# A change to a kernel

A Trainium2 kernel in raw Bass. Each change is traced through the code before it is run; then its result is given, and at the end why.

## The inputs

From the reference program:

~~~python
D_MODEL = 1024
BATCH = 1
SEQ = 256
DEPTH = 2
HEAD_DIM = 64
DIFF_HEADS = 4
FOX_HEADS = 8
DIFF_QK_WIDTH = 2 * DIFF_HEADS * HEAD_DIM
DIFF_V_WIDTH = DIFF_HEADS * 2 * HEAD_DIM
FOX_WIDTH = FOX_HEADS * HEAD_DIM
ROT_DIM = HEAD_DIM // 4
ROPE_THETA = 500000.0
Q_BLOCK = 128
N_GROUPS = 4
EXPERTS_PER_GROUP = 8
EXPERT_FF = 512
TOP_K_INNER = 2
EPS = 1e-6
SPLIT_SIZES = (DIFF_QK_WIDTH, DIFF_QK_WIDTH, DIFF_V_WIDTH, FOX_WIDTH, FOX_WIDTH, FOX_WIDTH, FOX_HEADS, 2 * D_MODEL)
IN_COLS = sum(SPLIT_SIZES)
kernel_name = "hybrid_diffattn_fox_hmoe_block"
_drawn_inputs = setup_inputs
def setup_inputs(seed: int = 0) -> dict:
    key = jax.random.key(seed)
    ks = jax.random.split(key, 26)
    f32 = jnp.float32
    L, D, d = DEPTH, D_MODEL, HEAD_DIM
    G, E, F = N_GROUPS, EXPERTS_PER_GROUP, EXPERT_FF
    def nrm(k, shape, scale):
        return jax.random.normal(k, shape, f32) * scale
    def gain(k, shape):
        return 1.0 + 0.05 * jax.random.normal(k, shape, f32)
    return {
        "x": jax.random.normal(ks[0], (BATCH, SEQ, D), f32),
        "positions": jnp.broadcast_to(jnp.arange(SEQ, dtype=jnp.int32), (BATCH, SEQ)),
        "ln1_g": gain(ks[1], (L, D)),
        "w_in": nrm(ks[2], (L, D, IN_COLS), D ** -0.5),
        "b_forget": 2.0 + 0.5 * jax.random.normal(ks[3], (L, FOX_HEADS), f32),
        "q_norm_diff_g": gain(ks[4], (L, d)),
        "k_norm_diff_g": gain(ks[5], (L, d)),
        "lam_q1": nrm(ks[6], (L, d), 0.1),
        "lam_k1": nrm(ks[7], (L, d), 0.1),
        "lam_q2": nrm(ks[8], (L, d), 0.1),
        "lam_k2": nrm(ks[9], (L, d), 0.1),
        "subln_g": gain(ks[10], (L, 2 * d)),
        "q_norm_fox_g": gain(ks[11], (L, d)),
        "k_norm_fox_g": gain(ks[12], (L, d)),
        "w_diff_out": nrm(ks[13], (L, DIFF_V_WIDTH, D), DIFF_V_WIDTH ** -0.5),
        "w_fox_out": nrm(ks[14], (L, FOX_WIDTH, D), FOX_WIDTH ** -0.5),
        "w_o": nrm(ks[15], (L, D, D), D ** -0.5),
        "ln2_g": gain(ks[16], (L, D)),
        "w_router_group": nrm(ks[17], (L, D, G), D ** -0.5),
        "b_router_group": nrm(ks[18], (L, G), 0.01),
        "w_router_expert": nrm(ks[19], (L, D, G * E), D ** -0.5),
        "b_router_expert": nrm(ks[20], (L, G * E), 0.01),
        "w_exp_gate": nrm(ks[21], (L, G, E, D, F), D ** -0.5),
        "w_exp_up": nrm(ks[22], (L, G, E, D, F), D ** -0.5),
        "w_exp_down": nrm(ks[23], (L, G, E, F, D), F ** -0.5),
    }
def setup_inputs(seed=0):
    import zlib
    import numpy as np
    out = dict(_drawn_inputs(seed))
    spreads = {}
    factors = {'lam_q2': 2.729, 'b_router_group': 3.937, 'b_router_expert': 3.041}
    for name, (base, spread) in spreads.items():
        noise = np.random.default_rng([zlib.crc32(name.encode()), seed]).standard_normal(out[name].shape)
        drawn = base * np.exp(spread * noise) if base else spread * noise
        out[name] = __import__('jax').numpy.asarray(drawn.astype(out[name].dtype))
    for name, factor in factors.items():
        out[name] = (out[name] * factor).astype(out[name].dtype)
    return out
~~~

## The kernel

This version passes the check below. Parts that the changes do not touch are left out, as marked.

~~~python
import math
from contextlib import ExitStack
import numpy as np
import concourse.bass as bass
from concourse import mybir
ALU = mybir.AluOpType
ACT = mybir.ActivationFunctionType
F32 = mybir.dt.float32
F32R = mybir.dt.float32r
I32 = mybir.dt.int32
AX = mybir.AxisListType
P = 128
D = 1024
T = 256
TT = T // P
L = 2
HD = 64
KD = D // P
DIFF = 4
FOX = 8
MAPS = 2 * DIFF + FOX
# ... lines 22 to 26 left out
G, EG = 4, 8
E = G * EG
FF = 512
KF = FF // P
NP = E // 2
CAP = 64
SCALE = HD ** -0.5
NEG = -1.0e30
SLOTS = 6
CHUNK = 4096
FZ = 6 * 512
AUG = HD + 2
FRONT = 14
DIFF_OUT, FOX_OUT, W_O = 10, 11, 12
SLOT_OF = [(n + 2) % 3 for n in range(FRONT)]
# ... lines 42 to 49 stand in the diff
STATS = [1, 1] + 4 * [TT * 8] + [TT * DIFF] + [1, 1]
NORM1, QK0, SUBLN, NORM2 = 0, 2, 6, 7
def last_unit(s):
    if s < 0 or s >= MAPS:
        return None
    if s < 2 * DIFF:
        return s // 2 if s % 2 else None
# ... lines 57 to 64 stand in the diff
                 lam_k2, subln_g, q_norm_fox_g, k_norm_fox_g, w_diff_out, w_fox_out, w_o, ln2_g, w_router_group,
                 b_router_group, w_router_expert, b_router_expert, w_exp_gate, w_exp_up, w_exp_down, out):
    with ExitStack() as ctx:
        def sb(name, shape, dt=F32):
            return ctx.enter_context(nc.sbuf_tensor(name, shape, dt))
        def sem(name):
            return ctx.enter_context(nc.semaphore(name))
        def sb_and_split(name, shape):
            at = -(-nc.sbuf_base // 32) * 32
            return sb(name, shape), nc.alloc_sbuf_tensor_at(name + "_split", shape, F32R, offset=at)
        ring, ring_split = sb_and_split("ring", [P, SLOTS, CHUNK])
        xr = sb("xr", [P, TT, D])
# ... lines 77 to 89 stand in the diff
                      for i in range(2)]
        merged_lo, merged_hi = gT_split[:, 0:KD, :], gT_split[:, KD:2 * KD, :]
        rows = qkf[:, 0:4 * 3 * P].rearrange("p (b n) -> p b n", b=4)
        dT = qkT[:, 0:4 * 2 * T].rearrange("p (b k t) -> p b k t", b=4, k=2)
# ... lines 94 to 99 stand in the diff
        act_gate = carve(1024, FF)
        hid = carve(1536, FF)
        hidT = carve(2048, FF).rearrange("p (f s) -> p f s", f=KF)
# ... lines 103 to 106 left out
        over_hid = gT[:, 0:4, :]
        over_act = gT[:, 4:8, :]
# ... lines 109 to 114 left out
        rank_w = sb("rank_w", [P, EG])
# ... lines 116 to 145 left out
        neg_max = sb("neg_max", [P, MAPS, 2])
        row_sum = sb("row_sum", [P, MAPS, 2])
        row_inv = sb("row_inv", [P, MAPS, 2])
        lg = sb("lg", [P, TT, G + E])
        r1 = sb("r1", [P, TT, 4])
# ... lines 151 to 156 stand in the diff
        gsel = sb("gsel", [P, TT, EG, G])
        chosen = sb("chosen", [P, TT, G, EG])
        gate = sb("gate", [P, TT, E])
        gate_over = sb("gate_over", [P, TT, E])
        place = sb("place", [P, TT, E])
# ... lines 162 to 164 left out
        ps = ctx.enter_context(nc.psum_tensor("ps", [P, 8, 512], F32))
        slot_full = [sem(f"slot_full{i}") for i in range(SLOTS)]
        angles_in, rows_in, x_loaded, params_in = sem("angles_in"), sem("rows_in"), sem("x_loaded"), sem("params_in")
        late_in = sem("late_in")
        w_hi, w_lo = sem("w_hi"), sem("w_lo")
        fz_w_hi, fz_w_lo = sem("fz_w_hi"), sem("fz_w_lo")
        consts_made, gains_psum, gains_sb = sem("consts_made"), sem("gains_psum"), sem("gains_sb")
        lam_sums, lam_exp, angles_ready, sincos_ready = sem("lam_sums"), sem("lam_exp"), sem("angles_ready"), sem("sincos_ready")
        meansq_ready, rstd_ready = sem("meansq_ready"), sem("rstd_ready")
        hn_ready, hT_psum, hT_act, hT_dve = sem("hn_ready"), sem("hT_psum"), sem("hT_act"), sem("hT_dve")
        h_hi_ready, h_lo_ready = sem("h_hi_ready"), sem("h_lo_ready")
        fz_psum, fz_bent, fz_ln, logf_ready = sem("fz_psum"), sem("fz_bent"), sem("fz_ln"), sem("logf_ready")
        logfT_psum, logf_sb, cum_psum = sem("logfT_psum"), sem("logf_sb"), sem("cum_psum")
        CUM = T + TT * FOX
        tok_psum, tok_sb, qk_ready = sem("tok_psum"), sem("tok_sb"), sem("qk_ready")
        qkT_psum, dT_sb, fT_sb = sem("qkT_psum"), sem("dT_sb"), sem("fT_sb")
        s_psum, max_ready, exp_done, p_ready = sem("s_psum"), sem("max_ready"), sem("exp_done"), sem("p_ready")
        pT_psum, pT_sb, pv_psum, pv_sb = sem("pT_psum"), sem("pT_sb"), sem("pv_psum"), sem("pv_sb")
        subln_ready = sem("subln_ready")
        gz_psum, gz_sb = sem("gz_psum"), sem("gz_sb")
        headT_psum, head_hi_ready, head_lo_ready = sem("headT_psum"), sem("head_hi_ready"), sem("head_lo_ready")
        y_psum, sum_ready, merged_hi_ready, merged_lo_ready, wo_psum = (sem("y_psum"), sem("sum_ready"),
                                                                       sem("merged_hi_ready"), sem("merged_lo_ready"), sem("wo_psum"))
        logits_psum, centred, route_exp, chosen_ready, pos_psum = sem("logits_psum"), sem("centred"), sem("route_exp"), sem("chosen_ready"), sem("pos_psum")
        pick_ready, gather_psum, gather_sb = sem("pick_ready"), sem("gather_psum"), sem("gather_sb")
        gu_psum, silu_done, hid_ready = sem("gu_psum"), sem("silu_done"), sem("hid_ready")
        down_psum, down_sb = sem("down_psum"), sem("down_sb")
        hidT_psum, hidT_sb = sem("hidT_psum"), sem("hidT_sb")
        pg_ready, spread_psum, spread_sb = sem("pg_ready"), sem("spread_psum"), sem("spread_sb")
        comb_psum, comb_added = sem("comb_psum"), sem("comb_added")
        ov_loaded, ov_gu, ov_silu, ov_hid, ov_down, ov_added = (sem("ov_loaded"), sem("ov_gu"), sem("ov_silu"),
# ... lines 196 to 208 stand in the diff
            return memory[:, s, :].rearrange("p (c n) -> p c n", c=KF)
        def part_of(memory, s, q, n):
            return memory[:, s, CHUNK // QUARTERS * q:CHUNK // QUARTERS * (q + n)]
        def front_used(l, n):
# ... lines 213 to 215 left out
                return gz_psum, l * 16 + 4 * (n - 5)
            if n < W_O:
# ... lines 218 to 224 stand in the diff
        @block.sync
        def _(sp):
            cols = [0, 512, 3 * 512, 4 * 512, 2 * 512, 5 * 512] + [FZ + FOX + 512 * j for j in range(4)]
            def load(dst, src, landed):
                sp.dma_start(dst, src).then_inc(landed, 16)
            def to_all(a):
                flat = a.rearrange("l n -> (l n)").unsqueeze(0)
                return flat.broadcast_to([P, flat.shape[1]]).rearrange("p (l n) -> p l n", l=L)
# ... lines 233 to 255 left out
            def front(l, first):
                for n in range(FRONT):
                    held = [m for m in range(n) if SLOT_OF[m] == SLOT_OF[n]]
                    if held:
                        sp.wait_ge(*front_used(l, held[-1]))
                    elif not first:
                        sp.wait_ge(*pair_used(l * NP - 1, PAIR_SLOT.index(SLOT_OF[n])))
                    dst = by_k(SLOT_OF[n])
                    if n < 10:
                        src = of_layer(w_in, l)[:, :, cols[n]:cols[n] + 512].rearrange("a (c p) n -> p (a c) n", p=P)
                    elif n < W_O:
                        dst = by_f(SLOT_OF[n])
                        src = of_layer([w_diff_out, w_fox_out][n - 10], l).rearrange("a (c p) n -> p (a c) n", p=P)
                    else:
                        h = 512 * (n - W_O)
                        src = of_layer(w_o, l)[:, :, h:h + 512].rearrange("a (c p) n -> p (a c) n", p=P)
                    sp.dma_start(dst, src).then_inc(slot_full[SLOT_OF[n]], 16)
                    if first and n == 0:
                        later_params()
                    if first and n == 2:
# ... lines 276 to 290 stand in the diff
                most = sp.value_load(flags[0:1, 0:1], min_val=0, max_val=T)
                before = sp.value_load(flags[0:1, 1:2], min_val=0, max_val=L)
                with sp.If(most > CAP):
                    def load_expert(e):
                        for i in range(3):
                            w = [w_exp_gate, w_exp_up, w_exp_down][i]
                            src = w[bass.ds(l * E + e, 1)].rearrange("a (c p) n -> p (a c) n", p=P)
                            sp.dma_start(by_k(i) if i < 2 else by_f(i), src).then_inc(ov_loaded, 16)
                    sp.wait_ge(down_psum, l * (2 * NP) + 2 * NP)
                    load_expert(0)
                    with sp.Fori(1, E) as e:
                        sp.wait_ge(ov_down, before * (4 * E) + 4 * e)
                        load_expert(e)
                    sp.wait_ge(ov_down, before * (4 * E) + 4 * E)
                    sp.sem_inc(ov_passed, 1)
# ... lines 306 to 311 left out
            sp.wait_ge(x_final, 1)
            sp.dma_start(out.rearrange("b (t p) d -> p (b t) d", p=P), xr[:, :, :]).then_inc(out_stored, 16)
            sp.wait_ge(out_stored, 16)
# ... lines 315 to 347 left out
        def _(act):
# ... lines 349 to 355 left out
            with act.Fori(0, L) as l:
                def split_hi(n, q, quarters):
                    if q == 0:
                        act.wait_ge(*front_full(l, n))
                        before = [m for m in range(n) if HI_SLOT[m] == HI_SLOT[n]]
                        if before:
                            act.wait_ge(*front_used(l, before[-1]))
                        elif n == W_O:
                            act.wait_ge(*front_used(l, 9))
                    act.activation(part_of(ring_split, HI_SLOT[n], q, quarters), part_of(ring, SLOT_OF[n], q, quarters),
                                   ACT.Copy).then_inc(w_hi, quarters)
# ... lines 367 to 379 left out
                split_hi(1, 2, 2)
                for j in range(6):
                    for t in range(TT):
                        act.wait_ge(tok_psum, l * 12 + 2 * j + t + 1)
                        src = ps[:, t, :]
                        if j < 2:
                            dst = qk_diff[:, j, t, :]
                        elif j < 4:
                            dst, src = qk_fox[:, j - 2, t, :, 0:HD], src.rearrange("p (m d) -> p m d", m=8)
# ... lines 389 to 397 stand in the diff
                        act.activation(fz_e[:, :], fz_e[:, :], ACT.Ln, bias=1.0).then_inc(fz_ln, 1)
                for m in range(FOX):
                    act.wait_ge(qkT_psum, l * 12 + 4 + m + 1)
                    act.activation(fT[0:AUG, m, :, :].rearrange("p k t -> p (k t)"), ps[0:AUG, 4 + m % 4, :],
                                   ACT.Copy).then_inc(fT_sb, 1)
                for s in range(MAPS + 2):
                    if s < MAPS:
                        buf = rows[:, s % 4, :]
                        act.wait_ge(max_ready, l * MAPS + s + 1)
# ... lines 407 to 411 left out
                        act.activation(gT[:, s, :], ps[:, s % 2, 0:T], ACT.Tanh, scale=0.5).then_inc(gz_sb, 1)
                    if s == MAPS:
# ... lines 414 to 418 left out
                    if u is not None:
                        act.wait_ge(pT_psum, l * UNITS + u + 1)
                        if u >= 2:
# ... lines 422 to 430 stand in the diff
                    act.activation(head_hi[:, 2 * b:2 * b + 2, :].rearrange("p c t -> p (c t)"), ps[:, 4 + b, :],
                                   ACT.Copy).then_inc(head_hi_ready, 1)
                split_hi(W_O, 2, 2)
                for b in range(4):
                    act.wait_ge(sum_ready, l * 4 + b + 1)
                    act.activation(merged_hi[:, 2 * b:2 * b + 2, :], gT[:, 2 * b:2 * b + 2, :],
                                   ACT.Copy).then_inc(merged_hi_ready, 1)
                    if b >= 2:
                        split_hi(W_O + 1, 2 * (b - 2), 2)
# ... lines 440 to 445 left out
                act.wait_ge(centred, l + 1)
# ... lines 447 to 453 stand in the diff
                    for h in range(2):
                        act.wait_ge(down_psum, 2 * r + (h + 1))
                        act.activation(down[:, 512 * h:512 * (h + 1)], ps[:, 4 + h, :], ACT.Copy).then_inc(down_sb, 1)
                with act.Fori(0, NP) as p:
                    pair(l * NP + p)
                most = act.value_load(flags[0:1, 0:1], min_val=0, max_val=T)
                before = act.value_load(flags[0:1, 1:2], min_val=0, max_val=L)
                with act.If(most > CAP):
                    with act.Fori(0, E) as e:
                        for f in range(KF):
                            act.wait_ge(ov_gu, before * (4 * E) + 4 * e + (f + 1))
                            act.activation(over_act[:, f, :], ps[:, f, 0:T], ACT.Silu).then_inc(ov_silu, 1)
        @block.vector
        def _(dve):
# ... lines 468 to 485 left out
            parts, rest = [], 2 * math.pi
# ... lines 487 to 503 left out
            dve.tensor_reduce(lam_s[:, :, :], lam_p[:, :, :, :], AX.X, ALU.add).then_inc(lam_sums, 1)
# ... lines 505 to 516 left out
            with dve.Fori(0, L) as l:
# ... lines 518 to 524 left out
                def split_lo(n, q, quarters):
                    dve.wait_ge(w_hi, l * SPLITS + (QUARTERS * n + q + quarters))
                    dve.tensor_tensor(part_of(ring_split, SLOT_OF[n], q, quarters), part_of(ring, SLOT_OF[n], q, quarters),
                                      part_of(ring_split, HI_SLOT[n], q, quarters).bitcast(F32),
                                      ALU.subtract).then_inc(w_lo, quarters)
# ... lines 530 to 534 left out
                for b in range(4):
                    dve.wait_ge(h_hi_ready, l * 4 + b + 1)
                    for c in (2 * b, 2 * b + 1):
                        last = dve.scalar_tensor_tensor(out=h_lo[:, c, :], in0=ps[:, b, (c % 2) * T:(c % 2 + 1) * T],
                                                        scalar=gains[:, bass.ds(l * KD + c, 1)],
                                                        in1=h_hi[:, c, :].bitcast(F32), op0=ALU.mult, op1=ALU.subtract)
                    last.then_inc(h_lo_ready, 1)
                    if b == 0:
                        split_lo(0, 0, 2)
                split_lo(0, 2, 2)
                dve.wait_ge(fz_w_hi, l + 1)
                dve.tensor_tensor(w_fz_lo[:, :, :], w_fz[:, bass.ds(l, 1), :, :].rearrange("p a c n -> p (a c) n"),
# ... lines 547 to 553 stand in the diff
                    dve.tensor_scalar(fz_n[:, :], fz_z[:, :], -1.0, None, ALU.mult)
# ... lines 555 to 561 stand in the diff
                    dve.wait_ge(tok_sb, l * 12 + 2 * j + 2)
                    if j == 0:
# ... lines 564 to 566 left out
                    else:
                        heads = [qk_fox[:, j - 2, t, :, 0:HD] for t in range(TT)]
# ... lines 569 to 574 left out
                    dve.tensor_reduce(meansq[:, k, :], squares.rearrange("p (m d) -> p m d", d=HD), AX.X,
                                      ALU.add).then_inc(meansq_ready, 1)
# ... lines 577 to 584 left out
                    for t in range(TT):
                        last = dve.tensor_tensor(heads[t], heads[t], gain, ALU.mult)
                    if j < 2:
# ... lines 588 to 596 left out
                        for t in range(TT):
                            a, b = heads[t][:, :, 0:HALF], heads[t][:, :, HALF:ROT]
                            dve.tensor_tensor(a, rot[:, 0, t], rot[:, 1, t], ALU.subtract)
                            last = dve.tensor_tensor(b, rot[:, 2, t], rot[:, 3, t], ALU.add)
                    elif j == 3:
                        dve.wait_ge(cum_psum, l + 1)
                        for t in range(TT):
                            cum = ps[:, 7, CUM + FOX * t:CUM + FOX * (t + 1)]
                            dve.tensor_scalar(qk_fox[:, 0, t, :, HD], cum, 1.0 / SCALE, None, ALU.mult)
                            dve.memset(qk_fox[:, 0, t, :, HD + 1], 1.0)
                            dve.memset(qk_fox[:, 1, t, :, HD], 1.0)
# ... lines 608 to 614 stand in the diff
                                        ps[:, 7, T:T + TT * FOX]).then_inc(logf_sb, 1)
                split_lo(6, 0, 2)
                split_lo(6, 2, 2)
# ... lines 618 to 625 stand in the diff
                    if b < 2:
                        dve.scalar_tensor_tensor(out=lo, in0=ps[:, b, :], scalar=sub_gain_now[:, :],
                                                 in1=hi.bitcast(F32), op0=ALU.mult,
                                                 op1=ALU.subtract).then_inc(head_lo_ready, 1)
                    else:
                        dve.tensor_tensor(lo, ps[:, 4 + b, :], hi.bitcast(F32),
                                          ALU.subtract).then_inc(head_lo_ready, 1)
                for s in range(MAPS + 2):
                    if s < MAPS:
                        buf = rows[:, s % 4, :]
                        dve.wait_ge(s_psum, l * MAPS + s + 1)
# ... lines 637 to 646 left out
                    if u is not None:
                        dve.wait_ge(exp_done, l * MAPS + s)
                        if u < DIFF:
# ... lines 650 to 658 left out
                            for q, (a, b) in enumerate(((0, P), (P, 3 * P))):
                                last = dve.scalar_tensor_tensor(
# ... lines 661 to 678 left out
                    if s == 10:
# ... lines 680 to 684 left out
                        dve.tensor_reduce(meansq[:, SUBLN, 0:TT * DIFF],
                                          sub_squares.rearrange("p t (h d) -> p (t h) d", h=DIFF), AX.X,
                                          ALU.add).then_inc(meansq_ready, 1)
                    if s == 12:
                        dve.wait_ge(rstd_ready, l * len(STATS) + SUBLN + 1)
                        for t in range(TT):
                            o = hn[:, t, 0:512].rearrange("p (h d) -> p h d", h=DIFF)
                            sc = rstd[:, SUBLN, DIFF * t:DIFF * (t + 1)].unsqueeze(2).broadcast_to([P, DIFF, 2 * HD])
# ... lines 693 to 699 stand in the diff
                def gated(branch, b):
                    g = gT[:, KD * branch + 2 * b:KD * branch + 2 * b + 2, :].rearrange("p c t -> p (c t)")
                    dve.wait_ge(y_psum, l * KD + (4 * branch + b + 1))
                    dve.scalar_tensor_tensor(out=g, in0=g, scalar=1.0, in1=ps[:, 4 + b if branch else DIFF_BANK[b], :],
                                             op0=ALU.add, op1=ALU.mult)
                def merged_low(b):
                    dve.wait_ge(merged_hi_ready, l * 4 + b + 1)
# ... lines 707 to 714 stand in the diff
                head_low(2)
                head_low(3)
                gated(0, 3)
                split_lo(W_O, 2, 2)
                for b in range(4):
                    gated(1, b)
                    done()
                    dve.tensor_tensor(gT[:, 2 * b:2 * b + 2, :], gT[:, 2 * b:2 * b + 2, :],
                                      gT[:, KD + 2 * b:KD + 2 * b + 2, :], ALU.add).then_inc(sum_ready, 1)
# ... lines 724 to 750 left out
                for t in range(TT):
                    dve.tensor_tensor(lg[:, t, :], ps[:, 4 + t, 0:G + E],
                                      br[:, bass.ds(l, 1), :].rearrange("p a n -> p (a n)"), ALU.add)
                done()
# ... lines 755 to 764 stand in the diff
                    dve.tensor_tensor(onehot, rk[:, :, 0:n], bc(r1[:, :, 3:4], n), ALU.is_equal)
                    done()
                dve.tensor_reduce(r1[:, :, 0:1], lg[:, :, 0:G], AX.X, ALU.max)
                done()
                dve.tensor_tensor(pg[:, :, :], lg[:, :, 0:G], bc(r1[:, :, 0:1], G), ALU.subtract)
                first_of(ohg[:, :, :], lg[:, :, 0:G], r1[:, :, 0:1], G)
                for t in range(TT):
# ... lines 772 to 794 stand in the diff
                done()
                first_of(oh2[:, :, :], gsel[:, :, :, 0], r1[:, :, 2:3], EG)
                dve.tensor_tensor(oh1[:, :, :], oh1[:, :, :], oh2[:, :, :], ALU.add)
                done()
                for t in range(TT):
# ... lines 800 to 805 stand in the diff
                done()
                dve.reciprocal(r1[:, :, 2:3], r1[:, :, 2:3])
                done()
                dve.tensor_tensor(pe_[:, :, :], pe_[:, :, :], bc(r1[:, :, 2:3], EG), ALU.mult)
                done()
                dve.tensor_tensor(pe_[:, :, :], pe_[:, :, :], bc(r1[:, :, 0:1], EG), ALU.mult)
# ... lines 812 to 836 left out
                def make_pick_gate(p):
                    for t in range(TT):
                        for e in range(2):
                            last = dve.tensor_scalar(pick_gate[:, t, CAP * e:CAP * (e + 1)], slot_no[:, :],
                                                     place[:, t, bass.ds(2 * p + e, 1)],
                                                     gate[:, t, bass.ds(2 * p + e, 1)], ALU.is_equal, ALU.mult)
                    last.then_inc(pg_ready, 1)
                def gathered(r):
                    g2 = gains[:, bass.ds(l * KD + L * KD, KD)].unsqueeze(2).broadcast_to([P, KD, P])
                    for h in range(2):
                        dve.wait_ge(gather_psum, 2 * r + (h + 1))
                        cs = slice(4 * h, 4 * h + 4)
                        dve.tensor_tensor(xg[:, cs, :], ps[:, h, :].rearrange("p (c s) -> p c s", c=4), g2[:, cs, :],
# ... lines 850 to 856 stand in the diff
                    dve.tensor_copy(spread, ps[:, 3, 0:T]).then_inc(spread_sb, 1)
                def add_pair(r):
                    for g in range(4):
# ... lines 860 to 862 left out
                        dve.tensor_tensor(xh, xh, ps[:, 6 + h, :], ALU.add).then_inc(comb_added, 1)
                def pair(p, first, last):
# ... lines 865 to 873 stand in the diff
                        gathered(r + 1)
                make_pick(0)
                make_pick_gate(0)
                gathered(l * NP)
                pair(0, True, False)
                with dve.Fori(1, NP - 1) as p:
                    pair(p, False, False)
                pair(NP - 1, False, True)
# ... lines 882 to 884 left out
                with dve.If(most > CAP):
                    with dve.Fori(0, E) as e:
                        for f in range(KF):
                            dve.wait_ge(ov_silu, before * (4 * E) + 4 * e + (f + 1))
                            dve.tensor_tensor(over_hid[:, f, :], over_act[:, f, :], ps[:, f, T:2 * T],
                                              ALU.mult).then_inc(ov_hid, 1)
                        for g in range(4):
                            t, h = g // 2, g % 2
                            dve.wait_ge(ov_down, before * (4 * E) + 4 * e + (g + 1))
                            xh = xr[:, t, 512 * h:512 * (h + 1)]
                            dve.scalar_tensor_tensor(out=xh, in0=ps[:, 4 + g, :],
                                                     scalar=gate_over[:, t, bass.ds(e, 1)], in1=xh, op0=ALU.mult,
                                                     op1=ALU.add).then_inc(ov_added, 1)
# ... lines 898 to 900 left out
        def _(pe):
            mm = nc.tensor.matmul
# ... lines 903 to 919 left out
            with pe.Fori(0, L) as l:
# ... lines 921 to 931 left out
                def split_done(n, quarters):
                    pe.wait_ge(w_lo, l * SPLITS + (QUARTERS * n + quarters))
# ... lines 934 to 990 left out
                def branch(i, b):
                    heads = [(head_hi[:, 4 * i + c, :], head_lo[:, 4 * i + c, :]) for c in range(KF)]
                    bank = 4 + b if i else DIFF_BANK[b]
# ... lines 994 to 997 left out
                for s in range(MAPS + 2):
                    if s < MAPS:
                        if s < 2 * DIFF:
                            m = s // 2 + DIFF * (s % 2)
                            half = slice(HD * (m % 2), HD * (m % 2 + 1))
# ... lines 1003 to 1005 left out
                        if s >= 2:
                            pe.wait_ge(max_ready, l * MAPS + s - 1)
# ... lines 1008 to 1027 left out
                    if u is not None:
# ... lines 1029 to 1032 left out
                        else:
                            pe.wait_ge(exp_done, l * MAPS + s)
# ... lines 1035 to 1039 left out
                    if u is not None:
# ... lines 1041 to 1046 left out
                        group(ps[:, 6 + u % 2, dv:2 * dv], [(b[:, P:2 * P], val[:, 0, v0:v0 + dv]),
                                                           (b[:, 2 * P:3 * P], val[:, 1, v0:v0 + dv])]).then_inc(pv_psum, 1)
# ... lines 1049 to 1095 left out
                group(ps[:, 6, 0:E], [(tri_strict[:, :], ch[0])])
                group(ps[:, 6, E:2 * E], [(ones[:, :], ch[0]), (tri_strict[:, :], ch[1])])
                group(ps[:, 6, 2 * E:3 * E], [(ones[:, :], ch[0]), (ones[:, :], ch[1])]).then_inc(pos_psum, 1)
                def gather(r):
                    pe.wait_ge(pick_ready, r + 1)
                    for c in range(KD):
                        last = group(ps[:, c // 4, P * (c % 4):P * (c % 4 + 1)],
                                     [(hn[:, t, P * c:P * (c + 1)], pick[:, t, :]) for t in range(TT)])
# ... lines 1104 to 1127 stand in the diff
                    last_t.then_inc(hidT_psum, 1)
                    pe.wait_ge(pg_ready, r + 1)
                    for t in range(TT):
                        last_t = nc.tensor.transpose(ps[:, 3, P * t:P * (t + 1)], pick_gate[:, t, :], ident[:, :])
                    last_t.then_inc(spread_psum, 1)
# ... lines 1133 to 1144 stand in the diff
                    pe.wait_ge(down_sb, 2 * r + 2)
                    pe.wait_ge(spread_sb, r + 1)
                    for g in range(4):
                        t, h = g // 2, g % 2
                        if g >= 2:
                            pe.wait_ge(comb_added, 4 * r + (g - 1))
# ... lines 1151 to 1157 stand in the diff
                most = pe.value_load(flags[0:1, 0:1], min_val=0, max_val=T)
                before = pe.value_load(flags[0:1, 1:2], min_val=0, max_val=L)
                with pe.If(most > CAP):
                    def over(e, first):
                        n = before * (4 * E) + 4 * e
                        pe.wait_ge(ov_loaded, before * (48 * E) + 48 * e + 48)
                        for f in range(KF):
                            for i in range(2):
                                last = group(ps[:, f, T * i:T * (i + 1)],
                                             [(by_k(i)[:, c, P * f:P * (f + 1)], hT[:, c, :]) for c in range(KD)])
                            last.then_inc(ov_gu, 1)
                        pe.wait_ge(ov_hid, n + 4)
                        if first:
                            pe.wait_ge(comb_added, l * (4 * NP) + 4 * NP)
# ... lines 1172 to 1202 left out
~~~

## The check

Each version is built for the chip and then run in the instruction-level simulator with its race detector on. The run must end, and the outputs must be finite and agree with the reference within bounds. A version can fail by a data race, a semaphore race, a deadlock, NaN or inf, wrong values, a read of memory that it has not written, or a refusal by the build. The simulator fills memory that was never written with NaN and refuses most reads of bytes that still belong to an earlier tile.

## Change 1, to the kernel above

~~~diff
--- before.py
+++ after.py
@@ -42,8 +42,9 @@
 HI_SLOT = [4 + n % 2 for n in range(W_O)] + [3, 4]
 HT_SLOT = 3
 PAIR_SLOT = [1, 5, 2, 3, 0, 4]
+EXTRA = 2
 FRONT_FILLS = [SLOT_OF.count(s) for s in range(SLOTS)]
-LAYER_FILLS = [n + NP for n in FRONT_FILLS]
+LAYER_FILLS = [FRONT_FILLS[s] + NP - (s in PAIR_SLOT[:EXTRA]) for s in range(SLOTS)]
 QUARTERS = 4
 SPLITS = FRONT * QUARTERS
 DIFF_BANK = [2, 3, 0, 1]
@@ -57,8 +58,13 @@
     return DIFF + s - 2 * DIFF
 def map_of_unit(u):
     return 2 * u + 1 if u < DIFF else 2 * DIFF + u - DIFF
-HI_STEP = {4 * (n - 7) - 1 + q: (n, q) for n in range(8, W_O) for q in range(QUARTERS)}
-LO_STEP = {s + 1: part for s, part in HI_STEP.items()}
+HI_STEP = {0: (7, 0, 2), 1: (7, 2, 2)}
+LO_STEP = {}
+for _n in range(8, W_O):
+    _a = 4 * (_n - 7)
+    HI_STEP.update({_a - 1: (_n, 0, 2), _a: (_n, 2, 1), _a + 1: (_n, 3, 1)})
+    LO_STEP.update({_a: (_n, 0, 1), _a + 1: (_n, 1, 2), _a + 2: (_n, 3, 1)})
+LO_STEP.update({1: (7, 0, 2), 2: (7, 2, 2)})
 def lam_init(l):
     return 0.8 - 0.6 * math.exp(-0.3 * l)
 def hybrid_trunk(nc, x, positions, ln1_g, w_in, b_forget, q_norm_diff_g, k_norm_diff_g, lam_q1, lam_k1, lam_q2,
@@ -77,13 +83,14 @@
         hn = sb("hn", [P, TT, D])
         hT = sb("hT", [P, KD, T])
         qkd, qkd_split = sb_and_split("qkd", [P, 2 * TT * 8 * HD])
-        qkf, qkf_split = sb_and_split("qkf", [P, 2 * TT * 8 * AUG])
+        vq, vq_split = sb_and_split("vq", [P, TT * 2 * 512 + 2 * TT * 8 * AUG])
+        qkf, qkf_split = vq[:, TT * 1024:TT * 1024 + 2 * TT * 8 * AUG], vq_split[:, TT * 1024:TT * 1024 + 2 * TT * 8 * AUG]
+        val = vq[:, 0:TT * 1024].rearrange("p (t n) -> p t n", t=TT)
         qkT = sb("qkT", [P, (4 + 8) * 2 * T])
-        val = sb("val", [P, TT, 2 * 512])
         gT, gT_split = sb_and_split("gT", [P, 2 * KD, T])
         pT = sb("pT", [P, 2, 3 * P])
         qk_diff = qkd[:, :].rearrange("p (k t n) -> p k t n", k=2, t=TT)
-        qk_fox = qkf[:, :].rearrange("p (k t m a) -> p k t m a", k=2, t=TT, m=8)
+        qk_fox = qkf.rearrange("p (k t m a) -> p k t m a", k=2, t=TT, m=8)
         head_lo = qkd_split[:, :].rearrange("p (c t) -> p c t", c=8)
         head_hi = qkf_split[:, 0:8 * T].rearrange("p (c t) -> p c t", c=8)
         h_hi, h_lo = [ring_split[:, HT_SLOT, KD * T * i:KD * T * (i + 1)].rearrange("p (c t) -> p c t", c=KD)
@@ -94,6 +101,7 @@
         fT = qkT[:, 4 * 2 * T:12 * 2 * T].rearrange("p (m k t) -> p m k t", m=8, k=2)
         squares = gT[:, 0:4, :].rearrange("p a b -> p (a b)")
         sub_squares = qkd[:, 0:TT * 512].rearrange("p (t n) -> p t n", t=TT)
+        extra = [vq[:, 0:CHUNK], gT[:, :, :].rearrange("p c t -> p (c t)")]
         def carve(at, n):
             return qkT[:, at:at + n]
         xg = carve(0, 1024).rearrange("p (c s) -> p c s", c=KD)
@@ -151,6 +159,7 @@
         pg = sb("pg", [P, TT, G])
         ohg = sb("ohg", [P, TT, G])
         pe_ = sb("pe_", [P, TT, EG])
+        lg_e = sb("lg_e", [P, TT, EG])
         oh1 = sb("oh1", [P, TT, EG])
         oh2 = sb("oh2", [P, TT, EG])
         rk = sb("rk", [P, TT, EG])
@@ -196,13 +205,17 @@
                                                                sem("ov_hid"), sem("ov_down"), sem("ov_added"))
         ANGLES, ROWS, PARAMS, LATE = TT + 4, 3, 2 * L + 4, 4
         ov_passed = sem("ov_passed")
+        extra_full = [sem(f"extra_full{i}") for i in range(EXTRA)]
         x_final, out_stored = sem("x_final"), sem("out_stored")
         def front_full(l, n):
             s = SLOT_OF[n]
             return slot_full[s], (l * LAYER_FILLS[s] + SLOT_OF[:n + 1].count(s)) * 16
         def pair_full(l, p, i):
+            if i < EXTRA and isinstance(p, int) and p == 1:
+                return extra_full[i], (l + 1) * 16
             s = PAIR_SLOT[i]
-            return slot_full[s], (l * LAYER_FILLS[s] + p + (FRONT_FILLS[s] + 1)) * 16
+            passed = 0 if i >= EXTRA or (isinstance(p, int) and p == 0) else 1
+            return slot_full[s], (l * LAYER_FILLS[s] + p + (FRONT_FILLS[s] + 1 - passed)) * 16
         def by_k(s, memory=ring):
             return memory[:, s, :].rearrange("p (c n) -> p c n", c=KD)
         def by_f(s, memory=ring):
@@ -218,7 +231,7 @@
                 return y_psum, l * KD + 4 * (n - 9)
             return wo_psum, l * 4 + (n - W_O + 3)
         def pair_used(r, i):
-            return (gu_psum, 2 * r + (i // 2 + 1)) if i < 4 else (down_psum, 2 * r + 2)
+            return (gu_psum, 4 * r + (i + 1)) if i < 4 else (down_psum, 2 * r + (i - 3))
         def of_layer(w, l):
             return w[bass.ds(l, 1)]
         block = ctx.enter_context(nc.Block())
@@ -276,15 +289,28 @@
                         router_params()
             def experts(l):
                 def pair_chunk(p, i):
-                    s = PAIR_SLOT[i]
-                    w = [w_exp_gate, w_exp_up, w_exp_down][i // 2]
-                    src = w[bass.ds(l * E + 2 * p + i % 2, 1)].rearrange("a (c p) n -> p (a c) n", p=P)
-                    sp.dma_start(by_k(s) if i < 4 else by_f(s), src).then_inc(slot_full[s], 16)
+                    w = [w_exp_gate, w_exp_up, w_exp_down][i // 2][bass.ds(l * E + 2 * p, 2)]
+                    if i < 4:
+                        src = w.rearrange("a (c k p) n -> p k (a c) n", k=2, p=P)[:, i % 2]
+                    else:
+                        src = w[:, :, 512 * (i % 2):512 * (i % 2 + 1)].rearrange("a (c p) n -> p (a c) n", p=P)
+                    first_extra = isinstance(p, int) and p == 1 and i < EXTRA
+                    dst = extra[i] if first_extra else ring[:, PAIR_SLOT[i], :]
+                    sp.dma_start(dst.rearrange("p (c n) -> p c n", c=8), src).then_inc(
+                        extra_full[i] if first_extra else slot_full[PAIR_SLOT[i]], 16)
                 for i in range(6):
                     held = [m for m in range(FRONT) if PAIR_SLOT[i] in (SLOT_OF[m], HI_SLOT[m])]
                     sp.wait_ge(*front_used(l, held[-1]))
                     pair_chunk(0, i)
-                with sp.Fori(1, NP) as p:
+                for i in range(EXTRA):
+                    pair_chunk(1, i)
+                for i in range(EXTRA, 6):
+                    sp.wait_ge(*pair_used(l * NP, i))
+                    pair_chunk(1, i)
+                for i in range(6):
+                    sp.wait_ge(*pair_used(l * NP + (0 if i < EXTRA else 1), i))
+                    pair_chunk(2, i)
+                with sp.Fori(3, NP) as p:
                     for i in range(6):
                         sp.wait_ge(*pair_used(l * NP + p - 1, i))
                         pair_chunk(p, i)
@@ -389,9 +415,10 @@
                         else:
                             dst = val[:, t, 512 * (j - 4):512 * (j - 3)]
                         act.activation(dst, src, ACT.Copy).then_inc(tok_sb, 1)
-                    split_hi(j + 2, 0, 2)
-                    split_hi(j + 2, 2, 2)
-                    if j == 0:
+                    if j < 5:
+                        split_hi(j + 2, 0, 2)
+                        split_hi(j + 2, 2, 2)
+                    if j == 1:
                         act.wait_ge(fz_bent, l + 1)
                         act.activation(fz_e[:, :], fz_n[:, :], ACT.Exp)
                         act.drain()
@@ -422,9 +449,7 @@
                             act.wait_ge(pv_psum, l * UNITS + u - 1)
                         act.activation(pT[:, u % 2, :], ps[:, 4 + u % 2, 0:3 * P], ACT.Copy).then_inc(pT_sb, 1)
                     if s in HI_STEP:
-                        split_hi(*HI_STEP[s], 1)
-                for s in range(MAPS + 2, max(HI_STEP) + 1):
-                    split_hi(*HI_STEP[s], 1)
+                        split_hi(*HI_STEP[s])
                 split_hi(W_O, 0, 2)
                 for b in range(2, 4):
                     act.wait_ge(headT_psum, l * 4 + b + 1)
@@ -447,7 +472,7 @@
                 act.activation(pg[:, :, :], pg[:, :, :], ACT.Exp)
                 act.activation(pe_[:, :, :], pe_[:, :, :], ACT.Exp).then_inc(route_exp, 1)
                 def pair(r):
-                    act.wait_ge(gu_psum, 2 * r + 1)
+                    act.wait_ge(gu_psum, 4 * r + 2)
                     act.activation(act_gate, ps[:, 2, :], ACT.Silu).then_inc(silu_done, 1)
                     act.wait_ge(hidT_psum, r + 1)
                     act.activation(hidT.rearrange("p f s -> p (f s)"), ps[:, 2, :], ACT.Copy).then_inc(hidT_sb, 1)
@@ -547,7 +572,7 @@
                                   w_fz_hi[:, :, :].bitcast(F32), ALU.subtract).then_inc(fz_w_lo, 1)
                 split_lo(1, 0, 2)
                 split_lo(1, 2, 2)
-                def forget():
+                def forget_bent():
                     dve.wait_ge(fz_psum, l + 1)
                     dve.tensor_scalar(fz_z[:, :], ps[0:FOX, 7, 0:T], bf[:, bass.ds(l, 1)], None, ALU.add)
                     done()
@@ -555,7 +580,7 @@
                     done()
                     dve.tensor_tensor(fz_n[:, :], fz_n[:, :], fz_z[:, :], ALU.min).then_inc(fz_bent, 1)
                     dve.tensor_scalar(fz_z[:, :], fz_z[:, :], 0.0, None, ALU.min)
-                    done()
+                def forget_log():
                     dve.wait_ge(fz_ln, l + 1)
                     dve.tensor_tensor(fz_n[:, :], fz_z[:, :], fz_e[:, :], ALU.subtract).then_inc(logf_ready, 1)
                 for j in range(4):
@@ -608,7 +633,9 @@
                             last = dve.tensor_scalar(qk_fox[:, 1, t, :, HD + 1], cum, -1.0 / SCALE, None, ALU.mult)
                     last.then_inc(qk_ready, 1)
                     if j == 0:
-                        forget()
+                        forget_bent()
+                    if j == 1:
+                        forget_log()
                     if j == 2:
                         dve.wait_ge(logfT_psum, l + 1)
                         dve.tensor_copy(log_f[:, :, :].rearrange("p t m -> p (t m)"),
@@ -618,8 +645,6 @@
                 for b in range(4):
                     dve.wait_ge(qkT_psum, l * 12 + b + 1)
                     dve.tensor_copy(dT[:, b, :, :].rearrange("p k t -> p (k t)"), ps[:, 2 + b, :]).then_inc(dT_sb, 1)
-                split_lo(7, 0, 2)
-                split_lo(7, 2, 2)
                 def head_low(b):
                     dve.wait_ge(head_hi_ready, l * 4 + b + 1)
                     hi, lo = [a[:, 2 * b:2 * b + 2, :].rearrange("p c t -> p (c t)") for a in (head_hi, head_lo)]
@@ -693,7 +718,7 @@
                             last = dve.tensor_tensor(o, o, sc, ALU.mult)
                         last.then_inc(subln_ready, 1)
                     if s in LO_STEP:
-                        split_lo(*LO_STEP[s], 1)
+                        split_lo(*LO_STEP[s])
                     if s == MAPS:
                         for b in range(2):
                             head_low(b)
@@ -707,8 +732,6 @@
                     dve.tensor_tensor(merged_lo[:, 2 * b:2 * b + 2, :], gT[:, 2 * b:2 * b + 2, :],
                                       merged_hi[:, 2 * b:2 * b + 2, :].bitcast(F32),
                                       ALU.subtract).then_inc(merged_lo_ready, 1)
-                for s in range(MAPS + 2, max(LO_STEP) + 1):
-                    split_lo(*LO_STEP[s], 1)
                 for b in range(3):
                     gated(0, b)
                 split_lo(W_O, 0, 2)
@@ -755,10 +778,9 @@
                 def bc(a, n):
                     return a.broadcast_to([P, TT, n])
                 def first_of(onehot, score, best, n):
-                    dve.tensor_tensor(onehot, score, bc(best, n), ALU.is_equal)
-                    done()
-                    dve.tensor_tensor(rk[:, :, 0:n], onehot, rank_w[:, 0:n].unsqueeze(1).broadcast_to([P, TT, n]),
-                                      ALU.mult)
+                    for t in range(TT):
+                        dve.scalar_tensor_tensor(out=rk[:, t, 0:n], in0=score[:, t], scalar=best[:, t, :],
+                                                 in1=rank_w[:, 0:n], op0=ALU.is_equal, op1=ALU.mult)
                     done()
                     dve.tensor_reduce(r1[:, :, 3:4], rk[:, :, 0:n], AX.X, ALU.max)
                     done()
@@ -772,23 +794,13 @@
                     dve.tensor_tensor(gsel[:, t], lg[:, t, G:G + E].rearrange("p (g e) -> p e g", g=G),
                                       ohg[:, t:t + 1, :].broadcast_to([P, EG, G]), ALU.mult)
                 done()
-                dve.tensor_reduce(pe_[:, :, :], gsel[:, :, :, :], AX.X, ALU.add)
-                done()
-                dve.tensor_reduce(r1[:, :, 1:2], pe_[:, :, :], AX.X, ALU.max)
-                done()
-                dve.tensor_tensor(pe_[:, :, :], pe_[:, :, :], bc(r1[:, :, 1:2], EG), ALU.subtract).then_inc(centred, 1)
-                dve.wait_ge(route_exp, l + 1)
-                dve.tensor_reduce(r1[:, :, 0:1], pg[:, :, :], AX.X, ALU.add)
-                dve.tensor_reduce(r1[:, :, 1:2], pe_[:, :, :], AX.X, ALU.add)
-                done()
-                dve.reciprocal(r1[:, :, 0:2], r1[:, :, 0:2])
-                done()
-                dve.tensor_tensor(pe_[:, :, :], pe_[:, :, :], bc(r1[:, :, 1:2], EG), ALU.mult)
-                done()
-                dve.tensor_reduce(r1[:, :, 2:3], pe_[:, :, :], AX.X, ALU.max)
-                done()
-                first_of(oh1[:, :, :], pe_[:, :, :], r1[:, :, 2:3], EG)
-                dve.scalar_tensor_tensor(out=gsel[:, :, :, 0], in0=oh1[:, :, :], scalar=-2.0, in1=pe_[:, :, :],
+                dve.tensor_reduce(lg_e[:, :, :], gsel[:, :, :, :], AX.X, ALU.add)
+                done()
+                dve.tensor_reduce(r1[:, :, 1:2], lg_e[:, :, :], AX.X, ALU.max)
+                done()
+                dve.tensor_tensor(pe_[:, :, :], lg_e[:, :, :], bc(r1[:, :, 1:2], EG), ALU.subtract).then_inc(centred, 1)
+                first_of(oh1[:, :, :], lg_e[:, :, :], r1[:, :, 1:2], EG)
+                dve.scalar_tensor_tensor(out=gsel[:, :, :, 0], in0=oh1[:, :, :], scalar=NEG, in1=lg_e[:, :, :],
                                          op0=ALU.mult, op1=ALU.add)
                 done()
                 dve.tensor_reduce(r1[:, :, 2:3], gsel[:, :, :, 0], AX.X, ALU.max)
@@ -800,6 +812,14 @@
                     last = dve.tensor_tensor(chosen[:, t], ohg[:, t, :].unsqueeze(2).broadcast_to([P, G, EG]),
                                              oh1[:, t:t + 1, :].broadcast_to([P, G, EG]), ALU.mult)
                 last.then_inc(chosen_ready, 1)
+                dve.wait_ge(route_exp, l + 1)
+                dve.tensor_reduce(r1[:, :, 0:1], pg[:, :, :], AX.X, ALU.add)
+                dve.tensor_reduce(r1[:, :, 1:2], pe_[:, :, :], AX.X, ALU.add)
+                done()
+                dve.reciprocal(r1[:, :, 0:2], r1[:, :, 0:2])
+                done()
+                dve.tensor_tensor(pe_[:, :, :], pe_[:, :, :], bc(r1[:, :, 1:2], EG), ALU.mult)
+                done()
                 dve.tensor_tensor(pe_[:, :, :], pe_[:, :, :], oh1[:, :, :], ALU.mult)
                 done()
                 dve.tensor_reduce(r1[:, :, 2:3], pe_[:, :, :], AX.X, ALU.add)
@@ -850,7 +870,7 @@
                                           ALU.mult).then_inc(gather_sb, 1)
                 def hidden(r):
                     dve.wait_ge(silu_done, r + 1)
-                    dve.wait_ge(gu_psum, 2 * r + 2)
+                    dve.wait_ge(gu_psum, 4 * r + 4)
                     dve.tensor_tensor(hid, act_gate, ps[:, 3, :], ALU.mult).then_inc(hid_ready, 1)
                 def spread_out(r):
                     dve.wait_ge(spread_psum, r + 1)
@@ -865,9 +885,9 @@
                     r = l * NP + p
                     if not last:
                         make_pick(p + 1)
-                    hidden(r)
                     if not first:
                         add_pair(r - 1)
+                    hidden(r)
                     spread_out(r)
                     if not last:
                         make_pick_gate(p + 1)
@@ -1104,24 +1124,30 @@
                         if c % 4 == 3:
                             last.then_inc(gather_psum, 1)
                 def both(bank, parts):
-                    for i, (a, bs) in enumerate(parts):
+                    for i, (a, b) in enumerate(parts):
                         for e in range(2):
                             half = slice(CAP * e, CAP * (e + 1))
-                            last = mm(ps[half, bank, :], a[:, half], bs[e], start=(i == 0), stop=(i == len(parts) - 1))
-                    return last
+                            last = mm(ps[half, bank, :], a[:, half], b[e], start=(i == 0), stop=(i == len(parts) - 1))
+                        yield i, last
                 def pair(p, first, last):
                     r = l * NP + p
                     if first:
                         gather(r)
                     pe.wait_ge(gather_sb, 2 * r + 2)
+                    def weights(i):
+                        w = extra[i] if i < EXTRA and isinstance(p, int) and p == 1 else ring[:, PAIR_SLOT[i], :]
+                        w = w.rearrange("p (a c n) -> p a c n", a=2, c=4)
+                        return [[w[:, e, c, :] for e in range(2)] for c in range(4)]
                     for i in range(2):
                         pe.wait_ge(*pair_full(l, p, 2 * i))
-                        pe.wait_ge(*pair_full(l, p, 2 * i + 1))
-                        ws = [by_k(PAIR_SLOT[2 * i + e]) for e in range(2)]
-                        both(2 + i, [(xg[:, c, :], [w[:, c, :] for w in ws]) for c in range(KD)]
-                             ).then_inc(gu_psum, 1)
-                    if not first:
-                        combine(r - 1)
+                        ws = weights(2 * i) + weights(2 * i + 1)
+                        for c, done_c in both(2 + i, [(xg[:, 2 * (c % 4) + c // 4, :], ws[c]) for c in range(KD)]):
+                            if c == 3:
+                                done_c.then_inc(gu_psum, 1)
+                                pe.wait_ge(*pair_full(l, p, 2 * i + 1))
+                        done_c.then_inc(gu_psum, 1)
+                        if i == 0 and not first:
+                            combine(r - 1)
                     pe.wait_ge(hid_ready, r + 1)
                     for f in range(KF):
                         last_t = nc.tensor.transpose(ps[:, 2, P * f:P * (f + 1)], hid[:, P * f:P * (f + 1)], ident[:, :])
@@ -1133,12 +1159,11 @@
                     if not last:
                         gather(r + 1)
                     pe.wait_ge(hidT_sb, r + 1)
-                    pe.wait_ge(*pair_full(l, p, 4))
-                    pe.wait_ge(*pair_full(l, p, 5))
                     for h in range(2):
-                        cols = slice(512 * h, 512 * (h + 1))
-                        both(4 + h, [(hidT[:, f, :], [by_f(PAIR_SLOT[4 + e])[:, f, cols] for e in range(2)]) for f in range(KF)]
-                             ).then_inc(down_psum, 1)
+                        pe.wait_ge(*pair_full(l, p, 4 + h))
+                        for f, done_f in both(4 + h, [(hidT[:, f, :], weights(4 + h)[f]) for f in range(KF)]):
+                            pass
+                        done_f.then_inc(down_psum, 1)
                     if not first:
                         pe.wait_ge(comb_added, 4 * r)
                 def combine(r):
@@ -1151,7 +1176,8 @@
                         group(ps[:, 6 + h, :], [(spread[:, P * t:P * (t + 1)], down[:, 512 * h:512 * (h + 1)])]
                               ).then_inc(comb_psum, 1)
                 pair(0, True, False)
-                with pe.Fori(1, NP - 1) as p:
+                pair(1, False, False)
+                with pe.Fori(2, NP - 1) as p:
                     pair(p, False, False)
                 pair(NP - 1, False, True)
                 combine(l * NP + NP - 1)
~~~

### Trace

1. Hunks in order.
 - Constants: `EXTRA = 2`; `LAYER_FILLS` drops one fill for slots 1 and 5.
 - `HI_STEP`/`LO_STEP`: rebuilt as (n, q, quarters) triples, with n = 7 moved into the attention loop.
 - Buffers: `vq` joins `val` and `qkf`; `extra` is `vq[:, 0:4096]` and all of `gT`; `lg_e` is new.
 - `extra_full`, `pair_full`, `pair_used`: new counts on `slot_full`, `gu_psum`, `down_psum`.
 - SP `experts`: chunks split by rows or columns rather than by expert; pair 1's first two chunks go to `extra`.
 - ACT: `split_hi(7)` leaves the j loop; exp/ln move to j == 1; the tail `split_hi` loop is removed; `gu_psum` wait is 4r+2.
 - DVE: `forget` is cut in two; `split_lo(7)` moves; the tail `split_lo` loop is removed; router reordered; `add_pair` precedes `hidden`.
 - PE: `both` becomes a generator; `combine(r-1)` sits between gate and up; pair 1 is unrolled.

2. Slot counts. SLOT_OF is 2,0,1,2,0,1,2,0,1,2,0,1,2,0, so FRONT_FILLS is [5,4,5,0,0,0]. Slot 1 (i = 0) gets 4 front fills, p = 0 as the 5th, and p = 2 as the 6th. `pair_full` asks 4+1 = 5 at p = 0 and 2+4+1-1 = 6 at p = 2. The last, p = 15, is the 19th, and LAYER_FILLS[1] = 4+16-1 = 19. Slot 5 gives 15 per layer in the same way. Pair 1 asks `extra_full` for (l+1)*16, with one DMA per layer. For i >= 2, `passed` is 0 and there are 16 fills. The counts agree.

3. Chunk contents. `"a (c k p) n -> p k (a c) n"` puts row 256c+128k+p in chunk k. a steps 1024 rows and c steps 256 rows four times, so (a c) merges. PE pairs ring c with `xg[:, 2 * (c % 4) + c // 4, :]`: c = 0 gives tile 0, c = 3 tile 6, c = 4 tile 1, c = 7 tile 7. These match. For down, a steps 512 rows and c 128 rows four times, and half h takes columns 512h onward; this matches `weights(4 + h)[f]`.

4. `gu_psum` gets one increment at c == 3 and one at the end for each i: 4r+1 to 4r+4. `pair_used` 4r+i+1, ACT's 4r+2 (gate complete) and DVE's 4r+4 all fit. The wait for chunk 2i+1 lies after the yield at c = 3 and before c = 4 is emitted, so that chunk is not read early.

5. Does `combine(r-1)` between gate and up close a cycle? It needs `down_sb` 2r and `spread_sb` r, both from pair r-1, and `comb_added` from `add_pair(r-1)`, now ahead of `hidden(r)` on DVE. `hidden(r)` needs up, which follows combine. There is no cycle. Bank 3 (the spread transpose) is rewritten by up only after combine's `pe.wait_ge(spread_sb, r + 1)` for r-1.

6. Are the `extra` bytes free? `vq` holds 2048+2112 = 4160 floats, so 4096 fit. SP issues pair 1's first chunks after `front_used(l, 13)` = (`wo_psum`, 4l+4). Every output-projection group has then completed, and with it the reads of `merged_hi`, `merged_lo` and the heads. Whether norm 2 uses `squares` in `gT` lies in lines that are left out; this stays open.

7. SP loads. Pair 2's i < 2 waits for pair 0's use of slots 1 and 5, and i >= 2 waits for pair 1's use. Pair 1's later chunks wait only for pair 0. The order unwinds.

8. `forget`: DVE posts `fz_bent` at j = 0; ACT takes it at j = 1 and posts `fz_ln`; DVE takes that at the end of its j = 1. `fz_z` is read after that wait and a whole j step of Vector operations. No cycle shows in the printed lines.

9. The router picks the top expert on `lg_e`, with NEG masking the first choice; `oh1` multiplies `pe_` only after `route_exp`. `first_of` takes a [P,1] scalar per t, which is legal on VectorE, and `lg_e` is written before its first read. This closes.

10. The high splits. MAPS = 16, so the loop runs s = 0..17. HI_STEP keys: 0,1 (n = 7); 3,4,5 (n = 8); 7,8,9; 11,12,13; and for n = 11, 15,16,17. All lie at or below 17, with 2+2 = 4 quarters for n = 7 and 2+1+1 = 4 for each of the others. Removing the ACT tail loses nothing.

11. The low splits. `LO_STEP.update({_a: (_n, 0, 1), _a + 1: (_n, 1, 2), _a + 2: (_n, 3, 1)})`. n = 8 has a = 4: keys 4,5,6. n = 9: 8,9,10. n = 10: 12,13,14. n = 11 has `_a = 4 * (11 - 7)` = 16: keys 16,17,18. Key 18 holds (11, 3, 1).

12. Who emits key 18? The DVE attention loop is `for s in range(MAPS + 2)`, ending at 17. The loop that covered the rest, `for s in range(MAPS + 2, max(LO_STEP) + 1): split_lo(*LO_STEP[s], 1)`, is deleted. Between the attention loop and `split_lo(W_O, 0, 2)` the printed lines hold only `gated`, `merged_low` and `for b in range(3): gated(0, b)`. So `split_lo(11, 3, 1)` is never issued: quarter 3 of slot 1 keeps unsplit weights and `w_lo` lacks one increment per layer.

13. The count in layer 0. After n = 10, `w_lo` is 44. Key 16 makes 45 and key 17 makes 47. `split_done(11, 4)` asks 4*11+4 = 48. `split_lo(W_O, 0, 2)` later brings 49, provided that PE has let `gated(0, 0..2)` through. Then `split_lo(W_O, 2, 2)` gives 51, and the four quarters of n = 13 give 55. All of n = 13 asks for 56 = SPLITS. PE's calls of `split_done` are left out, but the wait is `pe.wait_ge(w_lo, l * SPLITS + (QUARTERS * n + quarters))`, and the last quarter of the second `w_o` half must be waited for at 56.

14. Could layer 1 supply the missing increment? DVE reaches it only after layer 0's routing and expert pairs, which depend on `wo_psum`, which depends on that PE wait. SP too waits for `wo_psum` 4 before the chunks of slots 0 and 4. Nobody can move. If the interleaving left out puts PE's 48 before `y_psum` 3, the stall comes sooner, at 47.

15. Could another failure come first? If PE passes 48 at count 49, it takes raw weights as the low part of `w_fox_out`'s last quarter, which would give finite wrong values. The DMA of those bytes is ordered through `slot_full`, `w_hi` and `w_lo`, so that read is not unordered. The run does not reach the output comparison.

16. Weighing: the certain fault is the dropped step 18 of `LO_STEP`, which leaves `w_lo` at 55 of 56 in layer 0 on every schedule. The wrong weights are masked by the stall, and the `gT` question of step 6 is only possible. The forecast is a hang of PE on `w_lo`, with the other engines behind it.

Verdict before the run: it deadlocks (chance of passing: 3 in 100).

### Result

The version read memory that it had not written, or went out of bounds.

~~~text
RuntimeError: Attempt to read data for sbuf tensor ring_split_49 (id: 7) accessed memory that's potentially conflicting with
  - ring (line 75, 
~~~

## Trying a fix

Step 12 found it: key 18, `(11, 3, 1)`, is never issued. `ring_split` is what PE reads as low weights, while slot 1's last quarter was last written through `ring` (line 75; the message is cut there). Step 15's count of 49 likely let PE past 48.

~~~diff
--- before.py
+++ after.py
@@ -733,4 +733,6 @@
                                       merged_hi[:, 2 * b:2 * b + 2, :].bitcast(F32),
                                       ALU.subtract).then_inc(merged_lo_ready, 1)
+                for s in range(MAPS + 2, max(LO_STEP) + 1):
+                    split_lo(*LO_STEP[s])
                 for b in range(3):
                     gated(0, b)
~~~

The restored loop runs once, for step 18, and writes the last quarter through `ring_split`. It waits for `w_hi` 48, which ACT posts at its step 17. `w_lo` then reaches 48 before `w_o`, and 56 by the end of the layer. No buffer is added. The remaining risk is a hidden second fault: `extra` over `gT` beside the left-out second norm, or the expert counts. The printed orderings support both, so a pass is likely. Chance of passing: 86 in 100.

The patched version passed the check.

The pass bears out the dropped part and its count; the patched version was not run on a chip. Which instruction made the refused read stays unshown: naming PE rests on left-out lines, as the try's "likely" admits. The patch cures the fault. It keeps the rebuilt tables and gives up nothing of the change, only restoring a tail loop. Folding the part into key 17 as `(11, 1, 3)` is an untested alternative.

## Why change 1 failed

The check refuses most reads through one tensor's name of bytes last written through another's. On a shared counter, a wait for at least a count does not show that a given part was made when a later part's increment can fill the count in its place. Before the change, the tail loop issued every key above 17.

A chip would be harmed, by the code's own arithmetic: the full weight stands where the remainder belongs, and `w_lo` also ends a layer at 55 of 56. Not run.

The trace in hindsight. Steps 10 to 12 found the dropped call. Steps 15 and 16 went wrong in making the stall come first; step 14 is right that nothing in layer 0 supplies the 56th increment. Step 13 had the deciding number: "`split_lo(W_O, 0, 2)` later brings 49". Step 15 then said "The run does not reach the output comparison" and treated the raw read as merely "finite wrong values". It took DMA ordering through semaphores as enough, without asking under which name the bytes were last written.

The printed order makes the early stall unlikely: `for b in range(3): gated(0, b)`, then `split_lo(W_O, 0, 2)`, then `head_low(2)` and `head_low(3)`. The fox branch takes `head_lo[:, 4 * i + c, :]` with i = 1, whose chunks 4 to 7 those last two calls make, so its correct inputs are complete only after 49. Step 14 gave the stall at 47 only as a condition on lines left out, and the failing run ended in a refused read. The 55-of-56 shortage is a later fault with the same cause; in the patched version the four quarters of every front fill are counted.

To carry over. When a schedule table is shifted and its tail loop removed, compare its largest key with the loop's bound. For a skipped producer on a shared counter, check whether later increments satisfy its wait before forecasting a hang, and under which alias the bytes were last written.
